# A change to a kernel

A Trainium2 kernel in Tile. Each change is traced through the code before it is run; then its result is given, and at the end why.

## The inputs

From the reference program:

~~~python
D_MODEL = 1024
BATCH = 1
SEQ = 512
DEPTH = 1
N_HEADS = 8
HEAD_DIM = 64
W_ATTN = N_HEADS * HEAD_DIM
C_CONF = D_MODEL // 2
CONF_WIDTH = 31
C_SC = D_MODEL // 2
SC_WIDTH = 3
N_BRANCH = 3
D_FF = ((8 * D_MODEL + 2) // 3 + 255) // 256 * 256
BLOCK_Q = 128
EPS = 1e-6
SPLIT_SIZES = (W_ATTN, W_ATTN, W_ATTN, C_CONF, C_CONF, C_SC, C_SC, C_SC, N_BRANCH * D_MODEL)
SPLIT_IDX = tuple(int(i) for i in np.cumsum(SPLIT_SIZES)[:-1])
N_IN = int(sum(SPLIT_SIZES))
kernel_name = "hybrid_stickbreak_conformer_shortconv_gated"
_drawn_inputs = setup_inputs
def setup_inputs(seed: int = 0) -> dict:
    key = jax.random.key(seed)
    ks = jax.random.split(key, 20)
    f32 = jnp.float32
    def nrm(k, shape, fan_in):
        return jax.random.normal(k, shape, f32) * (fan_in ** -0.5)
    def gain(k, shape):
        return 1.0 + 0.05 * jax.random.normal(k, shape, f32)
    def small(k, shape):
        return 0.02 * jax.random.normal(k, shape, f32)
    L = DEPTH
    return {
        "x": jax.random.normal(ks[0], (BATCH, SEQ, D_MODEL), f32),
        "mix_norm_g": gain(ks[1], (L, D_MODEL)),
        "w_in": nrm(ks[2], (L, D_MODEL, N_IN), D_MODEL),
        "q_norm_g": gain(ks[3], (L, HEAD_DIM)),
        "k_norm_g": gain(ks[4], (L, HEAD_DIM)),
        "w_attn_out": nrm(ks[5], (L, W_ATTN, D_MODEL), W_ATTN),
        "conf_dw_w": nrm(ks[6], (L, CONF_WIDTH, C_CONF), CONF_WIDTH),
        "conf_dw_b": small(ks[7], (L, C_CONF)),
        "conf_ln_g": gain(ks[8], (L, C_CONF)),
        "conf_ln_b": small(ks[9], (L, C_CONF)),
        "w_conf_out": nrm(ks[10], (L, C_CONF, D_MODEL), C_CONF),
        "sc_conv_w": nrm(ks[11], (L, SC_WIDTH, C_SC), SC_WIDTH),
        "w_sc_out": nrm(ks[12], (L, C_SC, D_MODEL), C_SC),
        "gate_b": small(ks[13], (L, N_BRANCH, D_MODEL)),
        "w_o": nrm(ks[14], (L, D_MODEL, D_MODEL), D_MODEL),
        "ffn_norm_g": gain(ks[15], (L, D_MODEL)),
        "w_ffn_in": nrm(ks[16], (L, D_MODEL, 2 * D_FF), D_MODEL),
        "w_ffn_out": nrm(ks[17], (L, D_FF, D_MODEL), D_FF),
    }
def setup_inputs(seed=0):
    import zlib
    import numpy as np
    out = dict(_drawn_inputs(seed))
    spreads = {}
    factors = {'q_norm_g': 6.522,
     'k_norm_g': 8.0,
     'conf_dw_b': 4.864,
     'conf_ln_g': 3.39,
     'conf_ln_b': 8.0,
     'gate_b': 8.0}
    for name, (base, spread) in spreads.items():
        noise = np.random.default_rng([zlib.crc32(name.encode()), seed]).standard_normal(out[name].shape)
        drawn = base * np.exp(spread * noise) if base else spread * noise
        out[name] = __import__('jax').numpy.asarray(drawn.astype(out[name].dtype))
    for name, factor in factors.items():
        out[name] = (out[name] * factor).astype(out[name].dtype)
    return out
~~~

## The kernel

This version passes the check below.

~~~python
from contextlib import ExitStack
import concourse.bass as bass
import concourse.tile as tile
from concourse import mybir
from concourse._compat import with_exitstack
from concourse.masks import make_identity
F32 = mybir.dt.float32
F32R = mybir.dt.float32r
AF = mybir.ActivationFunctionType
ALU = mybir.AluOpType
PSUM = bass.MemoryType.PSUM
P = 128
S = 512
D = 1024
KT = D // P
NT = S // P
NH = 8
DFF = 2816
EPS = 1e-6
CW = 31
SCW = 3
BIG = 1e30
CONV_AT = (0, 27, 27, 27)
LAG = 7
PRIO = 300
TICKS = (3, 3)
CT = 4
C_CONF = CT * P
@with_exitstack
def hybrid_layer(ctx, tc, x, mix_norm_g, w_in, q_norm_g, k_norm_g, w_attn_out, conf_dw_w,
                 conf_dw_b, conf_ln_g, conf_ln_b, w_conf_out, sc_conv_w, w_sc_out, gate_b,
                 w_o, ffn_norm_g, w_ffn_in, w_ffn_out, out):
    nc = tc.nc
    x, w_in, w_o = x[0], w_in[0], w_o[0]
    w_attn_out, w_conf_out, w_sc_out = w_attn_out[0], w_conf_out[0], w_sc_out[0]
    w_ffn_in, w_ffn_out, out = w_ffn_in[0], w_ffn_out[0], out[0]
    pool = lambda name, **kw: ctx.enter_context(tc.tile_pool(name=name, **kw))
    cst = pool("cst", bufs=1)
    sb = pool("sb", bufs=1)
    ps = pool("ps", bufs=1, space=PSUM)
    BUFS = {"raw": 3, "wh": 3, "wl": 3, "u": 16, "m": 18, "b": 8, "v": 2, "cf": 5, "c": 4, "t": 6,
            "s": 2, "a": 4, "l0": 2, "l1": 1, "l2": 1, "mm": 4, "z": 3, "o": 1}
    count = [0]
    def alloc(tag, shape=(P, S), dt=F32):
        count[0] += 1
        where = ps if tag in ("mm", "z", "o") else sb
        return where.tile(list(shape), dt, tag=tag, name=f"{tag}_{count[0]}", bufs=BUFS[tag])
    def psum(tag="mm"):
        return alloc(tag)
    def tmp(dt=F32, shape=(P, S)):
        return alloc("t", shape, dt)
    def table(ins):
        tc.stamp_issue_order_token(ins.ins, "table")
    def exp_log():
        table(nc.scalar.preload_act_table_set("natural_log_exp_and_others"))
    def act(o, i, f, **kw):
        table(nc.scalar.activation(o, i, f, **kw))
    def split_to(hi, lo, src, copy=None):
        (copy or nc.scalar.copy)(hi, src)
        nc.vector.tensor_sub(lo, src, hi.bitcast(F32))
    def split(src, tag):
        hi, lo = alloc(tag, dt=F32R), alloc(tag, dt=F32R)
        split_to(hi, lo, src)
        return hi, lo
    def mm(o, lhsT, rhs, start, stop):
        nc.tensor.matmul(o, lhsT, rhs, start=start, stop=stop, skip_group_check=True)
    def mm3(o, a, b, start, stop):
        mm(o, a[0], b[0], start, False)
        mm(o, a[0], b[1], False, False)
        mm(o, a[1], b[0], False, stop)
    queue, later = [], []
    def defer(steps, fn):
        later.append([steps, fn])
    def tick(n=1):
        while n and (queue or later):
            if queue:
                try:
                    took = next(queue[0])
                except StopIteration:
                    queue.pop(0)
                    continue
            n -= 1
            for item in list(later):
                item[0] -= 1
                if item[0] <= 0 or not queue:
                    later.remove(item)
                    item[1]()
    def drain():
        while queue or later:
            tick()
    def call(fn):
        fn()
        return
        yield
    def raw(src, kt, width):
        with tc.high_priority():
            t = alloc("raw", (P, kt, width))
            nc.sync.dma_start(t, src.rearrange("(k p) n -> p k n", p=P))
        return t
    def wsplit(src):
        kt, n = src.shape[1], src.shape[2]
        with tc.high_priority():
            hi, lo = alloc("wh", (P, kt, n), F32R), alloc("wl", (P, kt, n), F32R)
            split_to(hi, lo, src)
        return hi, lo
    def unit(src, j, a, done):
        src, a = src(), a()
        w = wsplit(src[:, :, j * P:(j + 1) * P])
        kt = src.shape[1]
        o = psum()
        for k in range(kt):
            mm3(o, (w[0][:, k, :], w[1][:, k, :]), a[k], k == 0, k == kt - 1)
            if k == kt - 1:
                done(o)
            yield
    def once(fn):
        box = []
        def get():
            if not box:
                box.append(fn())
            return box[0]
        return get
    def in_raw(col, w=None):
        return once(lambda: raw((w_in if w is None else w)[:, col:col + 2 * P], KT, 2 * P))
    ctx.enter_context(tc.manual_schedule(engines={mybir.EngineType.PE}))
    def load_x(tag):
        t = []
        for i in range(NT):
            t.append([alloc(tag) for _ in range(2)])
            for n in range(2):
                nc.sync.dma_start(t[i][n], x[i * P:(i + 1) * P, n * S:(n + 1) * S])
        return t
    def xblock(t, i, f):
        return t[i][f // 4][:, f % 4 * P:(f % 4 + 1) * P]
    with tc.high_priority(offset=1000000):
        xt = load_x("m")
    rows_w = alloc("s", (P, P))
    rows = alloc("s", (P, P))
    rows_g = cst.tile([KT, P], F32, name="rows_g")
    nc.scalar.dma_start(rows_g, mix_norm_g[0].rearrange("(k p) -> k p", p=P))
    at = {}
    r = 0
    for name, src, n in (("dw_b", conf_dw_b[0], CT),
                         ("ln_g", conf_ln_g[0], CT), ("ln_b", conf_ln_b[0], CT),
                         ("sc_w", sc_conv_w[0].rearrange("t c -> (t c)"), SCW * CT),
                         ("gate_b", gate_b[0].rearrange("t c -> (t c)"), 3 * KT),
                         ("ffn_g", ffn_norm_g[0], KT)):
        nc.sync.dma_start(rows[r:r + n, :], src.rearrange("(k p) -> k p", p=P))
        at[name] = r
        r += n
    for name, src in (("q_g", q_norm_g), ("k_g", k_norm_g)):
        for h in range(2):
            nc.sync.dma_start(rows[r:r + 1, h * 64:(h + 1) * 64], src)
        at[name] = r
        r += 1
    nr = r
    nw = CW * CT
    nc.sync.dma_start(rows_w[:nw, :], conf_dw_w[0].rearrange("t (c p) -> (t c) p", p=P))
    ident_f = alloc("c", (P, P))
    make_identity(nc, ident_f)
    identr = cst.tile([P, P], F32R, name="identr")
    nc.gpsimd.tensor_copy(identr, ident_f)
    ident = identr.bitcast(F32)
    big_ident = cst.tile([P, P], F32R, name="big_ident")
    nc.gpsimd.tensor_scalar_mul(big_ident, ident_f, BIG)
    eps = cst.tile([P, 1], F32, name="eps")
    nc.gpsimd.memset(eps, EPS)
    cols = cst.tile([P, nr], F32, name="cols")
    cols_w = cst.tile([P, nw], F32, name="cols_w")
    cols_g = cst.tile([P, KT], F32, name="cols_g")
    def transpose_rows(dst, src, n):
        pt = psum("o")
        nc.tensor.transpose(pt[:, :n], src[:n, :], ident[:n, :n])
        nc.vector.tensor_copy(dst, pt[:, :n])
    def col(name, i=0):
        return cols[:, at[name] + i:at[name] + i + 1]
    def const(name, fill):
        t = cst.tile([P, P], F32R, name=name)
        f = tmp(shape=(P, P))
        fill(f)
        nc.gpsimd.tensor_copy(t, f)
        return t
    def filled(v):
        return lambda f: nc.gpsimd.memset(f, v)
    def below(v):
        def fill(f):
            nc.gpsimd.memset(f, v)
            nc.gpsimd.affine_select(f, f, [[-1, P]], ALU.is_ge, 0.0, base=0, channel_multiplier=1)
        return fill
    def heads(f):
        nc.gpsimd.memset(f, 0.0)
        for h in range(2):
            nc.gpsimd.memset(f[h * 64:(h + 1) * 64, h * 64:(h + 1) * 64], 1.0 / 64)
    def rsqrt(y, m, w):
        t, s = w
        act(t, m, AF.Ln, bias=eps)
        act(y, t, AF.Exp, scale=-0.5)
        nc.scalar.activation(s, y, AF.Square)
        nc.vector.scalar_tensor_tensor(t, m, eps, s, ALU.add, ALU.mult)
        nc.vector.tensor_scalar(t, t, -0.5, 1.5, ALU.mult, ALU.add)
        nc.vector.tensor_mul(y, y, t)
    exp_log()
    transpose_rows(cols_g, rows_g, KT)
    uT = [(alloc("u", dt=F32R), alloc("u", dt=F32R)) for _ in range(KT)]
    pts = [psum(tag) for tag in ["mm"] * 4 + ["z"] * 3 + ["o"]]
    with tc.high_priority(offset=1000000):
        for t in range(NT):
            st = cst.tile([P, 4], F32, name=f"st{t}")
            for n in range(2):
                junk = tmp()
                nc.scalar.activation(junk, xt[t][n], AF.Square, accum_out=st[:, n:n + 1],
                                     scale=1.0 / 32)
            nc.vector.tensor_add(st[:, 0:1], st[:, 0:1], st[:, 1:2])
            rsqrt(st[:, 1:2], st[:, 0:1], (st[:, 2:3], st[:, 3:4]))
            for n in range(2):
                nc.vector.tensor_scalar_mul(xt[t][n], xt[t][n], st[:, 1:2])
            for f in range(KT):
                nc.tensor.transpose(pts[f][:, t * P:(t + 1) * P], xblock(xt, t, f), ident)
        for f in range(KT):
            hi, lo = uT[f]
            g = cols_g[:, f:f + 1]
            nc.scalar.activation(hi, pts[f], AF.Copy, scale=g)
            nc.vector.scalar_tensor_tensor(lo, pts[f], g, hi.bitcast(F32), ALU.mult, ALU.subtract)
    U = lambda: uT
    neg_tri = const("neg_tri", below(-1.0))
    neg_ones = const("neg_ones", filled(-1.0))
    head_mean = const("head_mean", heads)
    cf = []
    marks = []
    def cf_gate(p):
        t = alloc("cf", (P, CW - 1 + S))
        nc.gpsimd.memset(t[:, :CW - 1], 0.0)
        act(t[:, CW - 1:], p, AF.Sigmoid)
        cf.append(t)
    def cf_val(i):
        def done(p):
            marks.append(nc.vector.tensor_mul(cf[i][:, CW - 1:], p, cf[i][:, CW - 1:]))
        return done
    cfg, cfv = [[in_raw(c + i * P) for i in (0, 2)] for c in (2048, 1536)]
    gates = [unit(cfg[i // 2], i % 2, U, cf_gate) for i in range(CT)]
    vals = [unit(cfv[i // 2], i % 2, U, cf_val(i)) for i in range(CT)]
    queue += gates[:2] + vals[:2] + gates[2:]
    tick(1)
    tick(19)
    transpose_rows(cols, rows, nr)
    q_g8 = cst.tile([P, 1], F32, name="q_g8")
    nc.vector.tensor_scalar_mul(q_g8, col("q_g"), 0.125)
    transpose_rows(cols_w, rows_w, nw)
    drain()
    own, other = [(0, 64), (64, 128)], [(64, 128), (0, 64)]
    pairs = [[[], []] for _ in range(NH // 2)]
    def head_norm(g, done):
        def start(p):
            q, sq, sh, sl = tmp(), tmp(), tmp(F32R), tmp(F32R)
            with tc.high_priority(offset=PRIO):
                nc.scalar.activation(sq, p, AF.Square)
                split_to(sh, sl, sq, nc.vector.tensor_copy)
            nc.scalar.activation(q, p, AF.Copy, scale=g)
            def mean():
                m = psum()
                mm(m, head_mean, sh, True, False)
                mm(m, head_mean, sl, False, True)
                y = tmp()
                with tc.high_priority(offset=PRIO):
                    rsqrt(y, m, (sq, tmp()))
                    nc.vector.tensor_mul(y, q, y)
                done(y)
            defer(LAG, mean)
        return start
    def queries(p):
        def done(q):
            for e in range(2):
                a, b = own[e], other[e]
                t1, t2 = alloc("m", dt=F32R), alloc("m", dt=F32R)
                src = q[a[0]:a[1], :]
                hi = t1[a[0]:a[1], :]
                nc.scalar.copy(hi, src)
                nc.scalar.copy(t1[b[0]:b[1], :], src)
                nc.vector.tensor_sub(t2[a[0]:a[1], :], src, hi.bitcast(F32))
                nc.vector.tensor_sub(t2[b[0]:b[1], :], src, hi.bitcast(F32))
                pairs[p][e] += [t1, t2]
        return head_norm(q_g8, done)
    def keys(p):
        def done(kk):
            for e in range(2):
                a, b = own[e], other[e]
                t1 = alloc("m", dt=F32R)
                src = kk[a[0]:a[1], :]
                hi = t1[a[0]:a[1], :]
                nc.scalar.copy(hi, src)
                nc.vector.tensor_sub(t1[b[0]:b[1], :], src, hi.bitcast(F32))
                pairs[p][e].append(t1)
        return head_norm(col("k_g"), done)
    vT = []
    def values():
        o = [psum(tag) for tag in ("z", "z", "z", "o")]
        for kk in range(0, KT, 4):
            t = raw(w_in[kk * P:(kk + 4) * P, 1024:1536], 4, S)
            for k2 in range(0, 4, 2):
                w = wsplit(t[:, k2:k2 + 2, :])
                for k1 in range(2):
                    k = kk + k2 + k1
                    for i in range(NT):
                        a = [u[:, i * P:(i + 1) * P] for u in uT[k]]
                        mm3(o[i], a, (w[0][:, k1, :], w[1][:, k1, :]), k == 0, k == KT - 1)
                        if k == KT - 1:
                            if not vT:
                                vT.extend(alloc("v", (P, 2, NH, 2, 64), F32R) for _ in range(2))
                            hv = vT[i // 2][:, i % 2]
                            split_to(hv[:, :, 0, :], hv[:, :, 1, :],
                                     o[i].rearrange("p (h d) -> p h d", h=NH))
                        yield
    GROUPS = ((3, 2), (1,), (0,))
    def attend(h, oT):
        e, pr = h % 2, h // 2
        q1, q2, k2 = pairs[pr][e]
        L = {}
        po = []
        st = {}
        def spans(g):
            c = 0
            for k in GROUPS[g]:
                yield k, slice(c, c + S - k * P), k * P
                c += S - k * P
        def scores(g):
            z = psum("z")
            n = sum(S - k * P for k in GROUPS[g])
            for i, (k, w, c) in enumerate(spans(g)):
                ks = k2[:, c:c + P]
                mm(z[:, w], ks, q1[:, c:], i == 0, False)
                mm(z[:, w.start:w.start + P], big_ident, neg_tri, False, False)
                mm(z[:, w], ks, q2[:, c:], False, True)
            t = alloc("s")[:, :n]
            z = z[:, :n]
            nc.scalar.activation(t, z, AF.Abs)
            act(t, t, AF.Exp, scale=-1.0)
            act(t, t, AF.Ln, bias=1.0)
            marks.append(nc.vector.scalar_tensor_tensor(t, z, 0.0, t, ALU.max, ALU.add))
            l = alloc(f"l{g}", (P, 2, n), F32R)
            split_to(l[:, 0, :], l[:, 1, :], t, nc.vector.tensor_copy)
            for k, w, c in spans(g):
                L[k] = l[:, :, w]
            st[g] = z, t
        def weights(g):
            z, t = st[g]
            for k, w, c in spans(g):
                for j in range(NT - 1, k, -1):
                    for part in range(2):
                        mm(z[:, w.start + j * P - c:w.stop], neg_ones, L[j][:, part, :], False,
                           False)
                for part in range(2):
                    mm(z[:, w], neg_tri, L[k][:, part, :], False, part == 1)
            act(t, z, AF.Exp)
            n = t.shape[1]
            ah, al = alloc("a", dt=F32R)[:, :n], alloc("a", dt=F32R)[:, :n]
            split_to(ah, al, t)
            st[g] = ah, al
        def mix(g):
            if g == 0:
                po.append(psum("o"))
            ah, al = st[g]
            for k, w, c in spans(g):
                hl = vT[k // 2][:, k % 2, h].rearrange("p i d -> p (i d)")
                mm(po[0][:, c:], hl, ah[:, w], k == NT - 1, False)
                mm(po[0][:, c:], hl, al[:, w], False, k == 0)
            if g == len(GROUPS) - 1:
                a, b = 64 * e, 64 * e + 64
                o = tmp()
                nc.scalar.copy(o[0:64, :], po[0][64:128, :])
                nc.vector.tensor_add(o[a:b, :], po[0][0:64, :], o[0:64, :])
                split_to(oT[0][a:b, :], oT[1][a:b, :], o[a:b, :])
        return scores, weights, mix
    hc = []
    def conv(y, pad, width, w, b):
        if b is None:
            nc.vector.tensor_scalar_mul(y, pad[:, :S], w(0))
        else:
            nc.vector.tensor_scalar(y, pad[:, :S], w(0), b, ALU.mult, ALU.add)
        for n in range(1, width):
            nc.vector.scalar_tensor_tensor(y, pad[:, n:n + S], w(n), y, ALU.mult, ALU.add)
        return y
    def short_conv(i):
        cg, ys = {}, {}
        def gate(j):
            def done(p):
                cg[j] = alloc("c")
                nc.scalar.copy(cg[j], p)
            return done
        def value(j):
            def done(p):
                pad = alloc("c", (P, SCW - 1 + S))
                nc.gpsimd.memset(pad[:, :SCW - 1], 0.0)
                nc.vector.tensor_mul(pad[:, SCW - 1:], p, cg[j])
                ys[j] = conv(alloc("c"), pad, SCW, lambda n: col("sc_w", n * CT + i + j), None)
            return done
        def last(j):
            def done(p):
                nc.vector.tensor_mul(ys[j], p, ys[j])
                hc.append(split(ys[j], "m"))
            return done
        for c, f in ((3584, gate), (2560, value), (3072, last)):
            t = in_raw(c + i * P)
            for j in range(2):
                yield unit(t, j, U, f(j))
    exp_log()
    merged = {}
    mT = []
    def branch(g, w, a, last=False):
        for f4 in range(0, KT, 4):
            wy = once(lambda f4=f4: raw(w[:, f4 * P:(f4 + 4) * P], CT, 4 * P))
            for f2 in range(f4, f4 + 4, 2):
                wg = in_raw(4096 + g * D + f2 * P)
                for j in range(2):
                    f = f2 + j
                    s = []
                    def gate(p, f=f, s=s):
                        s.append(tmp())
                        act(s[0], p, AF.Sigmoid, bias=col("gate_b", g * KT + f))
                    def product(y, f=f, s=s):
                        if f not in merged:
                            if f % 4 == 0:
                                merged["tile"] = alloc("v", (P, 4, S))
                            merged[f] = merged["tile"][:, f % 4, :]
                            nc.vector.tensor_mul(merged[f], y, s[0])
                        else:
                            nc.vector.tensor_mul(s[0], y, s[0])
                            nc.vector.tensor_add(merged[f], merged[f], s[0])
                        if last:
                            mT.append(split(merged[f], "m" if f < 4 else "b"))
                    yield unit(wg, j, U, gate)
                    yield unit(wy, f - f4, a, product)
    def query(p):
        return unit(once(lambda: raw(w_in[:, p * P:(p + 1) * P], KT, P)), 0, U, queries(p))
    def key(p):
        return unit(once(lambda: raw(w_in[:, 512 + p * P:512 + (p + 1) * P], KT, P)), 0, U, keys(p))
    queue += [query(0), key(0), values()]
    drain()
    oT = [(alloc("b", dt=F32R), alloc("b", dt=F32R)) for _ in range(NH // 2)]
    sc = list(short_conv(0))
    queue += [query(1), key(1), query(2), sc[0], key(2), sc[1], query(3), sc[2], key(3)]
    queue += sc[3:] + vals[2:]
    queue += short_conv(2)
    queue += branch(2, w_sc_out, lambda: hc)
    steps = []
    NG = len(GROUPS)
    for i in range(NH * NG + 2):
        if i < NH * NG:
            h, g = divmod(i, NG)
            if g == 0:
                head = attend(h, oT[h // 2])
            steps.append((head, g))
            with tc.high_priority(offset=PRIO):
                head[0](g)
        tick(TICKS[0])
        if 0 < i <= NH * NG:
            hd, g = steps[i - 1]
            with tc.high_priority(offset=PRIO):
                hd[1](g)
        tick(TICKS[1] if i < NH * NG else 8)
        if i > 1:
            hd, g = steps[i - 2]
            with tc.high_priority(offset=PRIO):
                hd[2](g)
    acc = []
    for i in range(CT):
        with tc.issue_after(marks[CONV_AT[i]].ins):
            acc.append(conv(alloc("cf"), cf[i], CW,
                            lambda n: cols_w[:, n * CT + i:n * CT + i + 1], col("dw_b", i)))
    def mean(t, n):
        h, l = tmp(F32R), tmp(F32R)
        nc.scalar.activation(h, t, AF.Copy, scale=-1.0 / n)
        nc.vector.scalar_tensor_tensor(l, t, -1.0 / n, h.bitcast(F32), ALU.mult, ALU.subtract)
        m = psum("z")
        def go():
            mm(m, neg_ones, h, True, False)
            mm(m, neg_ones, l, False, True)
        return m, go
    hb = []
    def conf_mean_start():
        t = tmp()
        nc.vector.tensor_add(t, acc[0], acc[1])
        for i in range(2, CT):
            nc.vector.tensor_add(t, t, acc[i])
        m, go = mean(t, C_CONF)
        def after():
            go()
            conf_var(m)
        defer(8, after)
    def conf_var(m):
        for i in range(CT):
            nc.vector.tensor_sub(acc[i], acc[i], m)
        t = tmp()
        nc.scalar.activation(t, acc[0], AF.Square)
        for i in range(1, CT):
            s = tmp()
            nc.scalar.activation(s, acc[i], AF.Square)
            nc.vector.tensor_add(t, t, s)
        v, go = mean(t, C_CONF)
        def after():
            go()
            conf_swish(v)
        defer(16, after)
    def conf_swish(v):
        exp_log()
        y = tmp()
        rsqrt(y, v, (tmp(), tmp()))
        for i in range(CT):
            nc.vector.tensor_mul(acc[i], acc[i], y)
            nc.vector.tensor_scalar(acc[i], acc[i], col("ln_g", i), col("ln_b", i), ALU.mult,
                                    ALU.add)
            s = tmp()
            act(s, acc[i], AF.Sigmoid)
            nc.vector.tensor_mul(acc[i], acc[i], s)
            hb.append(split(acc[i], "m"))
    bra = list(branch(0, w_attn_out, lambda: oT))
    queue += bra[:8] + [call(conf_mean_start)] + bra[8:]
    queue += branch(1, w_conf_out, lambda: hb, last=True)
    drain()
    def rows_product(w, cs, a, banks, done, lag=0):
        n = len(a)
        o = [psum(tag) for tag in banks]
        for k0 in range(0, n, 4):
            kn = min(4, n - k0)
            wt = raw(w[k0 * P:(k0 + kn) * P, cs], kn, S)
            ws = [wsplit(wt[:, i:min(i + 2, kn), :]) for i in range(0, kn, 2)]
            order = [(k, i) for k in range(kn) for i in range(NT)]
            if k0 + kn == n:
                order = [(k, i) for i in range(NT) for k in range(kn)]
            for k, i in order:
                u = [part[:, i * P:(i + 1) * P] for part in a[k0 + k]]
                part = ws[k // 2]
                mm3(o[i], u, (part[0][:, k % 2, :], part[1][:, k % 2, :]), k0 + k == 0,
                    k0 + k == n - 1)
                if k0 + k == n - 1:
                    done(i, o[i])
                yield
    BANKS = (("mm",) * 4, ("z", "z", "z", "o"))
    x1 = []
    for n in range(2):
        t = alloc("v", (P, NT, S))
        nc.sync.dma_start(t, x[:, n * S:(n + 1) * S].rearrange("(t p) f -> p t f", p=P))
        x1.append(t)
    u2 = []
    sumsq = alloc("cf")
    def turn(f):
        pt = psum()
        for t in range(NT):
            nc.tensor.transpose(pt[:, t * P:(t + 1) * P],
                                x1[f // 4][:, t, f % 4 * P:(f % 4 + 1) * P], ident)
        hi, lo = alloc("u", dt=F32R), alloc("u", dt=F32R)
        g = col("ffn_g", f)
        nc.scalar.activation(hi, pt, AF.Copy, scale=g)
        nc.vector.scalar_tensor_tensor(lo, pt, g, hi.bitcast(F32), ALU.mult, ALU.subtract)
        u2.append((hi, lo))
        s = tmp() if f else sumsq
        nc.scalar.activation(s, pt, AF.Square)
        if f:
            nc.gpsimd.tensor_add(sumsq, sumsq, s)
    for n in range(2):
        def add(i, o, n=n):
            nc.vector.tensor_add(x1[n][:, i, :], o, x1[n][:, i, :])
        queue.append(rows_product(w_o, slice(n * S, (n + 1) * S), mT, BANKS[n], add))
        if n == 1:
            tick(4)
            for f in range(4):
                turn(f)
                tick(4)
        drain()
    rstd = []
    def second_norm():
        m, go = mean(sumsq, D)
        def after():
            go()
            exp_log()
            rstd.append(alloc("cf"))
            rsqrt(rstd[0], m, (alloc("cf"), alloc("cf")))
        defer(8, after)
    half = DFF // P // 2
    later_h = []
    def ffn_in(c, h):
        for j0 in range(0, half, 2):
            n = min(2, half - j0)
            b = (c * half + j0) * P
            wg, wu = [once(lambda o=o, b=b, n=n: raw(w_ffn_in[:, o + b:o + b + n * P], KT, n * P))
                      for o in (0, DFF)]
            for j in range(n):
                pg = []
                def up(pu, pg=pg):
                    def fn():
                        g, u = tmp(), tmp()
                        nc.vector.tensor_mul(g, pg[0], rstd[0])
                        act(g, g, AF.Silu)
                        nc.vector.tensor_mul(u, pu, rstd[0])
                        nc.vector.tensor_mul(g, g, u)
                        h.append(split(g, "m" if len(h) < 9 else "b"))
                    if rstd:
                        fn()
                    else:
                        defer(9, fn)
                yield unit(wg, j, lambda: u2, pg.append)
                yield unit(wu, j, lambda: u2, up)
    for c in range(2):
        h = []
        queue.extend(ffn_in(c, h))
        if c == 0:
            tick(4)
            for f in range(4, KT):
                turn(f)
            tick(1)
            second_norm()
        drain()
        for n in range(2):
            cs = slice(n * S, (n + 1) * S)
            def add(i, o, n=n, cs=cs, c=c):
                if c == 0:
                    nc.vector.tensor_add(x1[n][:, i, :], o, x1[n][:, i, :])
                else:
                    y = tmp()
                    nc.vector.tensor_add(y, o, x1[n][:, i, :])
                    nc.scalar.dma_start(out[i * P:(i + 1) * P, cs], y)
            queue.append(rows_product(w_ffn_out[c * half * P:(c + 1) * half * P], cs, h, BANKS[n],
                                      add))
            drain()
_INS = ["x", "mix_norm_g", "w_in", "q_norm_g", "k_norm_g", "w_attn_out", "conf_dw_w", "conf_dw_b",
        "conf_ln_g", "conf_ln_b", "w_conf_out", "sc_conv_w", "w_sc_out", "gate_b", "w_o",
        "ffn_norm_g", "w_ffn_in", "w_ffn_out"]
_OUTS = [((1, 512, 1024), "float32")]
def kernel(**inputs):
    import numpy as _np
    import concourse.bacc as _bacc
    import concourse.tile as _tile
    from concourse import mybir as _mybir
    from concourse.bass_utils import run_bass_kernel_spmd as _run
    nc = _bacc.Bacc("TRN2", target_bir_lowering=False, num_devices=1)
    arrays, args = {}, []
    for name in _INS:
        a = _np.ascontiguousarray(inputs[name])
        arrays[f"in_{name}_dram"] = a
        args.append(nc.dram_tensor(f"in_{name}_dram", a.shape, _mybir.dt.from_np(a.dtype),
                                   kind="ExternalInput").ap())
    for i, (shape, dtype) in enumerate(_OUTS):
        dt = _mybir.dt.from_np(_np.dtype(dtype))
        args.append(nc.dram_tensor(f"out_{i}_dram", shape, dt, kind="ExternalOutput").ap())
    with _tile.TileContext(nc) as tc:
        hybrid_layer(tc, *args)
    r = _run(nc, [arrays], core_ids=[0])
    got = tuple(r.results[0][f"out_{i}_dram"] for i in range(len(_OUTS)))
    return got[0]
~~~

## The check

Each version is built for the chip and then run in the instruction-level simulator with its race detector on. The run must end, and the outputs must be finite and agree with the reference within bounds. A version can fail by a data race, a semaphore race, a deadlock, NaN or inf, wrong values, a read of memory that it has not written, or a refusal by the build. The simulator fills memory that was never written with NaN and refuses most reads of bytes that still belong to an earlier tile. Tile gives a tile its slot at its first write; tiles of one tag take their slots in the order in which the code first writes them, while other ready work may be reordered; a deadlock over slots is found when the kernel is built.

## Change 1, to the kernel above

~~~diff
--- before.py
+++ after.py
@@ -20,10 +20,11 @@
 CW = 31
 SCW = 3
 BIG = 1e30
-CONV_AT = (0, 27, 27, 27)
+CONV_AT = (0, 24, 25, 26)
 LAG = 7
 PRIO = 300
-TICKS = (3, 3)
+TICKS = (3, 3, 0)
+LAGS = (2, 1)
 CT = 4
 C_CONF = CT * P
 @with_exitstack
@@ -38,8 +39,8 @@
     cst = pool("cst", bufs=1)
     sb = pool("sb", bufs=1)
     ps = pool("ps", bufs=1, space=PSUM)
-    BUFS = {"raw": 3, "wh": 3, "wl": 3, "u": 16, "m": 18, "b": 8, "v": 2, "cf": 5, "c": 4, "t": 6,
-            "s": 2, "a": 4, "l0": 2, "l1": 1, "l2": 1, "mm": 4, "z": 3, "o": 1}
+    BUFS = {"raw": 3, "wh": 3, "wl": 3, "u": 16, "m": 16, "b": 8, "v": 2, "cf": 5, "c": 4, "t": 5,
+            "s": 3, "a": 4, "l0": 2, "l1": 2, "l2": 1, "mm": 3, "z": 4, "o": 1}
     count = [0]
     def alloc(tag, shape=(P, S), dt=F32):
         count[0] += 1
@@ -202,7 +203,7 @@
     exp_log()
     transpose_rows(cols_g, rows_g, KT)
     uT = [(alloc("u", dt=F32R), alloc("u", dt=F32R)) for _ in range(KT)]
-    pts = [psum(tag) for tag in ["mm"] * 4 + ["z"] * 3 + ["o"]]
+    pts = [psum(tag) for tag in ["mm"] * 3 + ["z"] * 4 + ["o"]]
     with tc.high_priority(offset=1000000):
         for t in range(NT):
             st = cst.tile([P, 4], F32, name=f"st{t}")
@@ -251,7 +252,7 @@
     pairs = [[[], []] for _ in range(NH // 2)]
     def head_norm(g, done):
         def start(p):
-            q, sq, sh, sl = tmp(), tmp(), tmp(F32R), tmp(F32R)
+            sh, sl, sq, q = tmp(F32R), tmp(F32R), tmp(), tmp()
             with tc.high_priority(offset=PRIO):
                 nc.scalar.activation(sq, p, AF.Square)
                 split_to(sh, sl, sq, nc.vector.tensor_copy)
@@ -293,7 +294,7 @@
         return head_norm(col("k_g"), done)
     vT = []
     def values():
-        o = [psum(tag) for tag in ("z", "z", "z", "o")]
+        o = [psum("z") for _ in range(NT)]
         for kk in range(0, KT, 4):
             t = raw(w_in[kk * P:(kk + 4) * P, 1024:1536], 4, S)
             for k2 in range(0, 4, 2):
@@ -437,30 +438,22 @@
     drain()
     oT = [(alloc("b", dt=F32R), alloc("b", dt=F32R)) for _ in range(NH // 2)]
     sc = list(short_conv(0))
-    queue += [query(1), key(1), query(2), sc[0], key(2), sc[1], query(3), sc[2], key(3)]
-    queue += sc[3:] + vals[2:]
-    queue += short_conv(2)
+    sc += list(short_conv(2))
+    queue += [query(1), sc[0], key(1), sc[1], sc[2], query(2), key(2), query(3), sc[3], key(3)]
+    queue += sc[4:6] + vals[2:] + sc[6:]
     queue += branch(2, w_sc_out, lambda: hc)
-    steps = []
+    heads_ = []
     NG = len(GROUPS)
-    for i in range(NH * NG + 2):
-        if i < NH * NG:
-            h, g = divmod(i, NG)
-            if g == 0:
-                head = attend(h, oT[h // 2])
-            steps.append((head, g))
-            with tc.high_priority(offset=PRIO):
-                head[0](g)
-        tick(TICKS[0])
-        if 0 < i <= NH * NG:
-            hd, g = steps[i - 1]
-            with tc.high_priority(offset=PRIO):
-                hd[1](g)
-        tick(TICKS[1] if i < NH * NG else 8)
-        if i > 1:
-            hd, g = steps[i - 2]
-            with tc.high_priority(offset=PRIO):
-                hd[2](g)
+    for i in range(NH * NG + LAGS[0] + LAGS[1]):
+        for lag, stage, ticks in ((0, 0, TICKS[0]), (LAGS[0], 1, TICKS[1]),
+                                  (LAGS[0] + LAGS[1], 2, TICKS[2])):
+            if lag <= i < NH * NG + lag:
+                h, g = divmod(i - lag, NG)
+                if stage == 0 and g == 0:
+                    heads_.append(attend(h, oT[h // 2]))
+                with tc.high_priority(offset=PRIO):
+                    heads_[h][stage](g)
+            tick(ticks)
     acc = []
     for i in range(CT):
         with tc.issue_after(marks[CONV_AT[i]].ins):
@@ -534,7 +527,7 @@
                 if k0 + k == n - 1:
                     done(i, o[i])
                 yield
-    BANKS = (("mm",) * 4, ("z", "z", "z", "o"))
+    BANKS = (("z",) * 4, ("mm", "mm", "mm", "o"))
     x1 = []
     for n in range(2):
         t = alloc("v", (P, NT, S))
@@ -592,7 +585,7 @@
                         act(g, g, AF.Silu)
                         nc.vector.tensor_mul(u, pu, rstd[0])
                         nc.vector.tensor_mul(g, g, u)
-                        h.append(split(g, "m" if len(h) < 9 else "b"))
+                        h.append(split(g, "m" if len(h) < 8 else "b"))
                     if rstd:
                         fn()
                     else:
~~~

### Trace

1. The diff, in order.
 - `CONV_AT` becomes (0, 24, 25, 26), indices into `marks`. `TICKS` gains a third entry, and `LAGS = (2, 1)` is new.
 - `BUFS`: m 18→16, t 6→5, s 2→3, l1 1→2, mm 4→3, z 3→4.
 - `pts` takes 3 mm, 4 z, 1 o.
 - `head_norm` changes the order of its four `tmp` calls.
 - `values` takes four z.
 - The queue around `short_conv` is reordered.
 - The attention loop is rewritten: weights two steps behind scores, mix three.
 - `BANKS` becomes z×4, then mm, mm, mm, o.
 - In the FFN, the m/b split moves from 9 to 8.

2. Space. PSUM tags sum to 3+4+1 = 8 banks, the whole of PSUM. In SBUF, m loses 4096 B, t loses 2048 B, s gains 2048 B, and l1 gains 2·384·4 = 3072 B, so the total shrinks by 1024 B per partition. It fits.

3. `pts`: eight tiles in eight banks, first written in order f = 0..7. The earlier `cols_g` transpose frees "o" after its copy. `values` then holds z×4 and leaves "o" free. The z tiles are freed by `split_to`, which reads `o[i]` after the last k. This closes.

4. Are all pairs ready when their head starts? A unit with kt = 8 takes 8 ticks, and its mean comes 6 ticks after its last one (`defer(LAG, mean)` is counted down in the same tick). `query(1)` ends at tick 8 with its mean at 14. `key(1)` ends at 24, mean 30. `query(2)` ends at 48, mean 54. `key(2)` ends at 56, mean 62. `query(3)` ends at 64, mean 70. `key(3)` ends at 80, mean 86. Each step spends 3+3+0 = 6 ticks, so head 2 starts after 36, head 4 after 72 and head 6 after 108. All keys precede their heads.

5. Does m = 16 suffice? Pair 0 takes 6, q1 makes 10, k1 makes 12. Head 0 has its last scores at i=2 and head 1 at i=5 (tick 30), so at tick 54 the four of q2 find room, as do k2 at 62 and q3 at 70. `hc` reaches 8 at tick 160, after head 7's scores at i=23. `hc` 8 plus `hb` 8 is 16. The m half of `mT` (8) replaces `hc`, which branch 2 has read by then. In the FFN, h takes 16 from m and 6 from b (8 exist). This closes exactly.

6. Attention buffers. At scores(i), items i-2 and i-1 still await weights: three z of 4 and three s of 3. The s slot of i-3 was released by weights(i-3) in the previous step.
 l0 of head h is written at 3h and last read by weights at 3h+4; its second successor comes at 3h+6, so 2 hold. l1 is written at 3h+1 and read until 3h+4, where the next scores come first, so it needs the new second slot. l2 is written at 3h+2 and last read at 3h+4; the next comes at 3h+5. Tag a holds two items of two tiles, 4. The last trip i=26 runs mix of item 23. No orphan is left.

7. t = 5 in `head_norm`. The first writes are still sq, sh, sl, q, whatever the order of the `tmp` calls. y is the fifth, and the scratch tile follows when the mean matmuls release sh and sl. A mix temporary in between is freed by its own `split_to`. This closes.

8. `CONV_AT`. `marks` has 2 early values, then scores and two later values, 28 in all. Values 2 and 3 land at ticks 104 and 112, indices 20 and 22. Indices 24 to 26 are the scores of i = 20 to 22, so they exist and come after every cf product.

9. `BANKS` at `w_o`. For n=0, four z are used and drained. For n=1 the code appends `rows_product(..., BANKS[n], add)`, then runs `tick(4)`, `turn(f)`, `tick(4)`. Which banks does the generator hold at the first `turn`? With k0=0, `order` is k-major: the four ticks are (0,0), (0,1), (0,2), (0,3). They write `o[0]`, `o[1]`, `o[2]` in mm and `o[3]` in "o". All three mm slots are now taken.

10. When are these released? `done(i, o[i])` runs only if `k0 + k == n - 1`, where this n is `len(a)` = 8. Matmuls with k=7 lie in the second k0 block, ticks 17 to 32: that block is i-major, so `o[0]` finishes at tick 20, `o[1]` at 24, `o[2]` at 28. `turn(0)` comes after tick 4, and turns 1 to 3 after 8, 12 and 16.

11. What does `turn(0)` need? `pt = psum()` is tag "mm", and its first write is `nc.tensor.transpose(pt[:, ...])`. That is a fourth live mm tile with 3 slots. The slot is freed only by `add` reading `o[0]`, which needs the `o[0]` matmuls at ticks 17 to 20.
 Could those go ahead of the transpose? The kernel enters `tc.manual_schedule(engines={mybir.EngineType.PE})`, so TensorE keeps written order, and the Trainium skill's PSUM page has matmuls starting and completing in program order. The transpose waits for a release behind itself on its own queue. In the old code these banks were z, z, z, o with mm wholly free, so no such cycle existed.

12. Elsewhere with `BANKS`: the FFN output products run no `turn` between their ticks. In the first FFN, turns 4 to 7 have one mm held by the gate unit and two slots rotating, while `second_norm` uses z. Those places close.

13. Weighing: spaces, m, t, l1 and attention lags balance. The cycle of step 11 is independent of timing: the transpose of `turn(0)` needs an mm slot held by `o[0..2]`, whose finishing matmuls follow it in TensorE order. Slots are assigned at build, so the forecast is a deadlock over slots found there.

Verdict before the run: it deadlocks (chance of passing: 3 in 100).

### Result

The version deadlocked.

~~~text
DeadlockException: Deadlock detected!
Tile wh_694_3973 (needed by I-3975, InstTensorCopy from kernel.py::60) is waiting for a slot of tag 'wh' of pool 'sb' (bufs=3); all of that tag's slots are held by wh_672_3865, wh_674_3869, wh_692_3969.
Tile mm_676_3885 (needed by I-3886, InstMatmult from kernel.py::541) is waiting for a slot of tag 'mm' of pool 'ps' (bufs=3); all of that tag's slots are held by mm_667_3859, mm_668_3860, mm_669_3861.
Tile raw_740_4234 (needed by I-4235, InstDMACopy from kernel.py::99) is waiting for a slot of tag 'raw' of pool 'sb' (bufs=3); all of that tag's slots are held by raw_691_3967, raw_696_4029, raw_719_4113.
If the tiles on a line above must be live at the same time, raise bufs= for their tag or give some of them another tag.
  line 637, in kernel: with _tile.TileContext(nc) as tc:
~~~

## Trying a fix

Step 11 found this fault: mm_667, mm_668 and mm_669 are `o[0]` to `o[2]` of the second `w_o` product, and mm_676 is the `pt` of `turn(0)`. The full wh and raw tags are prefetch behind it. The turns need mm free, so the two bank sets trade order.

~~~diff
--- before.py
+++ after.py
@@ -528,5 +528,5 @@
                     done(i, o[i])
                 yield
-    BANKS = (("z",) * 4, ("mm", "mm", "mm", "o"))
+    BANKS = (("mm", "mm", "mm", "o"), ("z",) * 4)
     x1 = []
     for n in range(2):
~~~

The first product drains before the turns, so its adds free all three mm slots without needing a later matmul. The second holds only z×4, exactly that tag's four slots. The new adjacency is mm after the last unit of each branch or FFN half, whose readers need no TensorE work, and `second_norm` after z, which the adds free. Bank and byte totals stay unchanged. The remaining risk is a fault the build had not reached in the FFN, or one that only the simulator shows. Chance of passing: 90 in 100.

The patched version passed the check.

The run confirms that trading the two bank sets cures the fault. The patched version was not run on a chip. The change's tags, counts and lags stay; given up is its bank order, so the first product of a pair now waits for mm slots of the units before it. In the forecast, "of each branch" is too wide: only branch 1 directly precedes a `rows_product`.

## Why change 1 failed

The rule that decides the case comes from `tc.manual_schedule` and from `BUFS`: a tile that TensorE, whose order is fixed, first writes in the middle of an accumulation needs a slot that no accumulator holds when its release needs matmuls written later for TensorE. Before the change the second product took z, z, z, o, which left all four mm slots to the turns.

On a chip. The build stops while the instructions are being ordered, so no program exists and nothing reaches a chip.

The trace in hindsight. The forecast was right, by the right cause; steps 9 to 11 decided it. Recounting the 1024 B saved, the query and key ticks, the tag counts, the 28 marks and the 27 trips gives the same numbers. The first run had reached `turn(0)`, so it bore out the slot closings up to `w_o` only. The patched version's pass adds the slot closings of the FFN, with m = 16 and the split at 8, and the values and the absence of races under the simulator. Step 12 judged the FFN with the change's own bank order, which no run tested there; the pass covers the traded order.

To carry over. When PSUM tags are re-dealt between accumulators and other work, list which tiles are still open at each point where another generator's ticks are interleaved, and check that a tile first written there has a slot not held by an accumulation that finishes later in the fixed TensorE order.
